# A change to a kernel

A Trainium2 kernel in raw Bass. Each change is traced through the code before it is run; then its result is given, and at the end why.

## The inputs

From the reference program:

~~~python
D_MODEL = 1024
BATCH = 1
SEQ = 256
DEPTH = 1
HG_HEADS = 8
HG_KEY_DIM = 128
HG_VAL_DIM = D_MODEL // HG_HEADS
HG_KEY = HG_HEADS * HG_KEY_DIM
HG_VAL = HG_HEADS * HG_VAL_DIM
HG_CHUNK = 64
SG_GROUPS = 8
SG_GROUP_DIM = 64
SG_WIDTH = SG_GROUPS * SG_GROUP_DIM
SG_CHUNK = 128
FFN_HIDDEN = ((8 * D_MODEL // 3 + 255) // 256) * 256
PLE_DIM = 256
EPS = 1e-6
IN_SPLITS = (HG_KEY, HG_KEY, HG_KEY, HG_VAL, HG_VAL, SG_WIDTH, SG_WIDTH, D_MODEL, D_MODEL)
N_IN = HG_KEY * 3 + HG_VAL * 2 + SG_WIDTH * 2 + D_MODEL * 2
HEAD_DIM_A = 64
N_HEADS_A = 8
WIDTH_A = N_HEADS_A * HEAD_DIM_A
DILATED_BRANCHES = ((128, 1), (512, 4), (2048, 16))
N_HEADS_B = 8
QK_NOPE_DIM = 64
QK_ROPE_DIM = 32
V_HEAD_DIM = 64
QK_HEAD_DIM_B = QK_NOPE_DIM + QK_ROPE_DIM
Q_LORA_RANK = 768
KV_LORA_RANK = 256
WIDTH_B = N_HEADS_B * V_HEAD_DIM
ROPE_THETA = 10000.0
MIX_WIDTH = WIDTH_A + WIDTH_B
D_FF = 4 * D_MODEL
REL_BUCKETS = 32
REL_MAX_DIST = 2048
Q_BLOCK = 128
IN_WIDTH = sum(IN_SPLITS_2)
def setup_inputs(seed=0):
    out = dict(first_inputs(seed))
    for name, value in second_inputs(seed + 1).items():
        if name != "x":
            out[name + "_2"] = value
    return out
def setup_inputs(seed=0):
    import zlib
    import numpy as np
    out = dict(_drawn_inputs(seed))
    spreads = {}
    factors = {'sg_ln_b': 5.306,
     'norm_mix_g_2': 5.322,
     'qnorm_a_g_2': 8.0,
     'knorm_a_g_2': 8.0,
     'cq_norm_g_2': 8.0,
     'ckv_norm_g_2': 8.0,
     'qnorm_b_g_2': 8.0,
     'knorm_b_g_2': 8.0,
     'norm_ffn_g_2': 5.669}
    for name, (base, spread) in spreads.items():
        noise = np.random.default_rng([zlib.crc32(name.encode()), seed]).standard_normal(out[name].shape)
        drawn = base * np.exp(spread * noise) if base else spread * noise
        out[name] = __import__('jax').numpy.asarray(drawn.astype(out[name].dtype))
    for name, factor in factors.items():
        out[name] = (out[name] * factor).astype(out[name].dtype)
    return out
~~~

## The kernel

This version passes the check below. Parts that the changes do not touch are left out, as marked.

~~~python
from contextlib import ExitStack
import numpy as np
import concourse.bass as bass
from concourse import mybir
F32 = mybir.dt.float32
F32R = mybir.dt.float32r
I32 = mybir.dt.int32
ALU = mybir.AluOpType
ACT = mybir.ActivationFunctionType
AX = mybir.AxisListType.X
P = 128
T = 256
D = 1024
DT = D // P
UNIT = 2048
RING = 3
SLOTS = 4
# ... lines 18 to 23 left out
U_ZV, U_ZU = 0, 2
U_Q = (4, 10)
U_ZI, U_GA, U_ZG, U_GB = 16, 20, 24, 28
U_WB, U_WA, U_WOUT, U_PLE = 32, 34, 38, 42
U_F1 = 43
PAIRS1 = FFN // 256
U_PG = U_F1 + 3 * PAIRS1
U_CQ = U_PG + 4
U_CKV, U_KA, U_KR, U_QA = U_CQ + 3, U_CQ + 4, U_CQ + 6, U_CQ + 7
U_VA, U_UK, U_UQ = U_CQ + 9, U_CQ + 11, U_CQ + 12
U_WO = U_UQ + 3
# ... lines 35 to 40 stand in the diff
GATE_BANKS, UP_BANKS = (0, 1), (2, 7)
ENTRY_BANKS = ((0, 2), (3, 4), (1, 7))
SHARED = (3, 4, 5)
B_BANKS = ((2, 7), (3, 4))
MERGED_BANKS = (5, 6, 3, 4)
HEADS_BANK = (7,) * 7 + (4,)
PLE_EARLY = 6
QUERY_BANKS = ((0, 1), (2, 0))
VB_BANKS = (2, 6)
TURN_BANKS = (1, 1, 0, 0)
PAR = {}
# ... lines 52 to 85 left out
def fill_counts():
    before, count = [], [0] * RING
    for u in range(UNITS):
# ... lines 89 to 105 left out
TOKEN = dict(mo=(2, 0, 1, 7), ff=(3, 4, 5, 6), out=(3, 4, 5, 6))
# ... lines 107 to 124 left out
def first_piece(i):
    if i < 8:
        return i // 4, slice(512 * (i % 4), 512 * (i % 4) + 512)
    return 2, slice(1024 * (i - 8), 1024 * (i - 8) + 1024)
# ... lines 129 to 178 left out
def build_blocks(nc, w, xT, pT, par, cst, lvl, sgw, sgb, lnr, rel, oneh, maskb, pos, out):
    scratch = nc.dram_tensor("bias_scratch", [HEADS, 512], F32, kind="Internal").ap()
    ctx = ExitStack()
    with ctx:
# ... lines 183 to 185 left out
        def sem(name):
            if name not in sems:
                sems[name] = ctx.enter_context(nc.semaphore(name))
            return sems[name]
        whi = sb("whi", [P, SLOTS, UNIT], F32R)
        with nc.sbuf_tensor("raw", [P, SLOTS, UNIT], F32) as raw:
            pass
        wlo = sb("wlo", [P, SLOTS, UNIT], F32R)
        xx = sb("xx", [P, 20, 2, T], F32R)
        xh, xl = xx[:, :, 0, :], xx[:, :, 1, :]
# ... lines 196 to 213 left out
        ps = [ctx.enter_context(nc.psum_tensor(f"ps{b}", [P, 512], F32)) for b in range(8)]
        def view(at, tiles, inner=T):
            return work[:, at * T:(at + tiles) * T].rearrange("p (n t) -> p n t", t=inner)
        def columns(half):
            return slice(512 * half, 512 * half + 512)
        def by_rows_part(v, slot, k):
            return v[:, slot, :].rearrange("p (n k c) -> p n k c", n=4, k=4)[:, :, k, :]
# ... lines 221 to 268 left out
        wtile = work[:, 0:P]
# ... lines 270 to 277 left out
        otok, r2 = view(40, 8, D), nt[:, 2, 0:2]
# ... lines 279 to 318 left out
        def _(sp):
            for k, pieces in enumerate(PIECES):
                sp.dma_start(x[:, 2 * k:2 * k + 2, :], xT[:, 2 * k:2 * k + 2, :]).then_inc(sem(f"x_in{k}"), 16)
                for i in pieces:
                    u, cols = first_piece(i)
                    if reused(i):
                        sp.wait_ge(sem(PIECE_SIGNALS[i]), 16)
                    sp.dma_start(raw[:, u, cols], w[stored(u)][:, cols]).then_inc(sem(PIECE_SIGNALS[i]), 16)
            for u in range(3, UNITS):
                if u >= SLOTS:
                    sp.wait_ge(sem("unit_used"), u + 1 - SLOTS)
                if by_rows(u):
                    first, half = row_pair(u)
# ... lines 332 to 347 left out
            sp.wait_ge(sem("out_sent"), 16 * len(OUT_PARTS))
        @block.gpsimd
        def _(pool):
            nc.gpsimd.memset(half_s[:, :], -0.5).then_inc(sem("half"), 1)
            pool.wait_ge(sem("half"), 1)
# ... lines 353 to 367 left out
            def keys_update(g, lv):
                half = 1 << (lv - 1)
# ... lines 370 to 375 left out
                for d in range(2):
                    pair = decay(g, d, lv - 1).rearrange("p (n two) -> p n two", two=2)
                    v = G[g]["K"][d].rearrange("p h (n two w) -> p (h n) two w", two=2, w=half)[:, :, d, :]
                    ins = nc.gpsimd.tensor_tensor(v, v, pair[:, :, 1 - d:2 - d].broadcast_to([P, n, half]), ALU.mult)
# ... lines 380 to 423 left out
            def rotate(g, t):
# ... lines 425 to 428 left out
                for half in range(2):
                    other = qtok[:, t, 4 * g:4 * g + 4, 80 - 16 * half:96 - 16 * half]
                    sines = qrope[:, t:t + 1, 32 + 16 * half:48 + 16 * half].broadcast_to([P, 4, 16])
                    nc.gpsimd.tensor_tensor(turn_b[:, :, 16 * half:16 * half + 16], other, sines, ALU.mult).then_inc(sem("rot"), 1)
                pool.wait_ge(sem("rot"), 3 * n)
                nc.gpsimd.tensor_tensor(q_, turn_a, turn_b, ALU.add).then_inc(sem("q_rot"), 1)
# ... lines 435 to 448 left out
        def _(act):
            A = nc.scalar.activation
            def split_hi(u):
                slot = u % SLOTS
                act.wait_ge(sem(f"raw_in{slot}"), raw_count(u))
# ... lines 454 to 460 left out
            def filled(u):
                act.wait_ge(sem("unit_used"), u + 1)
# ... lines 463 to 482 left out
            def first_hi(i):
                u, cols = first_piece(i)
                act.wait_ge(sem(PIECE_SIGNALS[i]), 32 if reused(i) else 16)
                A(whi[:, u, cols], raw[:, u, cols], ACT.Copy).then_inc(sem(split_signal("hi", i)[0]), 1)
# ... lines 487 to 498 left out
            act.wait_ge(sem("half"), 1)
# ... lines 500 to 518 left out
            def hgrn_act(kind, g, lv):
                H = G[g]
                if kind == "level" and lv in (0, 8):
                    act.wait_ge(sem(f"lv_mm{g}"), lv + 1)
                    for s in range(2):
                        cols = (s if lv == 0 else 1 - s) * P
# ... lines 525 to 553 left out
            for u in range(4, 32):
# ... lines 555 to 594 left out
                elif u < U_GA:
                    if (u - U_ZI) % 2 == 1:
                        filled(u)
                        half = (u - U_ZI) // 2
# ... lines 599 to 621 left out
            def tile_square(name, b):
                A(ysq[:, b, :], ps[TOKEN[name][b]][:, :], ACT.Square, accum_out=ffsum[:, b:b + 1]).then_inc(sem("norm_sq"), 1)
# ... lines 624 to 691 left out
            for b in range(4):
                if b < 3:
                    act.wait_ge(sem("ff_bank"), b + 1)
                else:
                    filled(U_PG - 1)
# ... lines 697 to 705 left out
            for m in range(4):
                u = U_PG + m
                filled(u)
# ... lines 709 to 720 left out
            def keys_evac_tok():
                filled(U_KA + 1)
# ... lines 723 to 726 left out
            def queries_evac_tok():
                filled(U_QA + 1)
# ... lines 729 to 761 left out
            filled(U_KR)
# ... lines 763 to 778 left out
            act.wait_ge(sem("half"), 1)
            A(warm[:, :], half_s[:, 0:1], ACT.Exp)
            def softmax_exp(p, ahead_of_last=None):
# ... lines 782 to 785 left out
                for hh in range(2):
                    for s in range(2):
                        sl = slice(0, P) if s == 0 else slice(P, 384)
# ... lines 789 to 805 left out
            def keys_copy(t):
                if t == 0:
                    act.wait_ge(sem("uk_mm"), 1)
                else:
                    filled(U_UK)
                src = ps[1 + t][:, :].rearrange("p (h c) -> p h c", c=64)
                hs = slice(HEADS * t, HEADS * t + HEADS)
# ... lines 813 to 821 left out
            def queries_evac(g):
                if g == 0:
                    act.wait_ge(sem("uq_mm"), 1)
                else:
                    filled(U_UQ + 2)
# ... lines 827 to 833 left out
            filled(U_VA + 1)
# ... lines 835 to 886 left out
            def relu_pair(j, u, bank):
                act.wait_ge(sem("unit_used"), u + 1)
                if j >= 1:
                    act.wait_ge(sem("hid2_y"), j)
                A(silu, ps[bank][:, :], ACT.Relu).then_inc(sem("relu"), 1)
            relu_pair(0, U_F2, 5)
            hidden_hi(0, "hid2", 8, 0)
            split_hi(U_F2 + RING)
            for j in range(1, PAIRS2):
                u = U_F2 + 2 * j - 1
                low_copy(u, 0, lows[j % 2])
                ahead(u)
                low_copy(u, 1, lows[j % 2])
                hidden_hi(j, "hid2", 8 + 2 * (j % 3), j % 3)
                ahead(u + 1)
# ... lines 902 to 911 stand in the diff
        @block.vector
        def _(dve):
            V = nc.vector
            chained = [0]
            def count(ins):
                chained[0] += 1
                ins.then_inc(sem("dve_chain"), 1)
            def link(ins):
                count(ins)
                dve.wait_ge(sem("dve_chain"), chained[0])
            def split_lo(u):
                dve.wait_ge(sem("hi_ready"), u + 1)
                lo, full, hi = (part_of(v, u) for v in (wlo, raw, whi))
# ... lines 925 to 928 left out
            def ahead(u):
                if u + RING < UNITS:
# ... lines 931 to 934 left out
            def norm_factors(name, n, w=2):
                dve.wait_ge(sem("norm_stats"), before("st", name) + 1)
                V.tensor_scalar(eps_s[:, 0:w], ps[7][:, 0:w], EPS, None, ALU.add).then_inc(sem("eps_added"), 1)
                dve.wait_ge(sem("rtok"), n + 1)
                V.tensor_copy((rx if w == 2 else rxc)[:, :, :], rtok[:, n, 0:w].unsqueeze(2).broadcast_to([P, w, P])).then_inc(sem("norm_factors"), 1)
            def fold(sq):
                for n in (4, 2, 1):
                    ins = V.tensor_tensor(sq[:, 0:n, :], sq[:, 0:n, :], sq[:, n:2 * n, :], ALU.add)
# ... lines 943 to 945 left out
            def fold_pair(sq, k):
                if k:
                    link(V.tensor_tensor(sq[:, 0:2, :], sq[:, 0:2, :], sq[:, 2 * k:2 * k + 2, :], ALU.add))
                if k == 3:
                    V.tensor_tensor(sq[:, 0, :], sq[:, 0, :], sq[:, 1, :], ALU.add).then_inc(sem("folded"), 1)
            def gained_lo(name, gain, dst, k):
                dve.wait_ge(sem("act_hi"), before("hi", name) + k + 1)
                for t in (2 * k, 2 * k + 1):
                    ins = V.scalar_tensor_tensor(xl[:, dst + t, :], x[:, t, :], col(gain, t), xh[:, dst + t, :].bitcast(F32),
# ... lines 955 to 958 left out
            def scaled(u, dst):
                dve.wait_ge(sem("unit_used"), u + 1)
# ... lines 961 to 963 left out
            V.memset(wtile, 1.0).then_inc(sem("warm_set"), 1)
            V.memset(mean_s[:, :], 1.0 / D).then_inc(sem("warm_set"), 1)
            dve.wait_ge(sem("par_in"), 16)
            def first_lo(i):
                u, cols = first_piece(i)
                name, n = split_signal("hi", i)
                dve.wait_ge(sem(name), n)
                V.tensor_tensor(wlo[:, u, cols], raw[:, u, cols], whi[:, u, cols].bitcast(F32), ALU.subtract)\
                    .then_inc(sem(split_signal("lo", i)[0]), 1)
            def first_sum(k):
                dve.wait_ge(sem("norm_sq"), k + 1)
                link(V.tensor_tensor(sq1[:, 0:2, :], sq1[:, 0:2, :], sq1[:, 2 * k:2 * k + 2, :], ALU.add))
            for k, pieces in enumerate(PIECES):
                dve.wait_ge(sem(f"x_in{k}"), 16)
                gained_lo("n1", "mix_pre", 0, k)
                for i in pieces:
# ... lines 980 to 982 left out
                    if i == 7:
                        first_sum(2)
                        first_sum(3)
                        V.tensor_tensor(sq1[:, 0, :], sq1[:, 0, :], sq1[:, 1, :], ALU.add).then_inc(sem("folded"), 1)
# ... lines 987 to 994 left out
            V.tensor_scalar(lb[:, 2, :], lb[:, 0, :], -1.0, 1.0, ALU.mult, ALU.add).then_inc(sem("lb"), 1)
# ... lines 996 to 1004 left out
            V.tensor_scalar(rs[:, 4:6], mv[:, :, 1], EPS, None, ALU.add).then_inc(sem("vn"), 1)
# ... lines 1006 to 1010 left out
            for s in range(2):
                V.scalar_tensor_tensor(vn[:, s, :], zv[:, s, :], rs[:, 8 + s:9 + s], lnr_s[:, 1, :], ALU.mult, ALU.add)\
# ... lines 1013 to 1018 left out
            def tree_update(g, lv):
                half = 1 << (lv - 1)
                pairs = [decay(g, d, lv - 1).rearrange("p (n two) -> p n two", two=2) for d in range(2)]
                n = 4 * T // (2 * half)
                for d in range(2):
                    v = G[g]["Q"][d].rearrange("p h (n two w) -> p (h n) two w", two=2, w=half)[:, :, 1 - d, :]
                    last = V.tensor_tensor(v, v, pairs[d][:, :, d:d + 1].broadcast_to([P, n, half]), ALU.mult)
# ... lines 1026 to 1033 left out
            def hgrn_dve(kind, g, lv):
                H = G[g]
                if kind == "ksum":
                    V.tensor_tensor(H["ksum"], H["K"][0], H["K"][1], ALU.add).then_inc(sem("ksum"), 1)
# ... lines 1038 to 1056 left out
            def heads_sums(g):
# ... lines 1058 to 1060 left out
                V.tensor_scalar(sums, sums, 1.0 / P, EPS, ALU.mult, ALU.add).then_inc(sem("tile_eps"), 1)
# ... lines 1062 to 1068 left out
            def heads_lo_turned(j):
                dve.wait_ge(sem("act_hi"), before("hi", "a") + j + 1)
                for h in (2 * j, 2 * j + 1):
                    ins = V.scalar_tensor_tensor(xl[:, 8 + h, :], ps[3 + j][:, (h % 2) * T:(h % 2 + 1) * T], col("hg_norm", h),
                                                 xh[:, 8 + h, :].bitcast(F32), ALU.mult, ALU.subtract)
                ins.then_inc(sem("act_lo"), 1)
            for u in range(2, 32):
                if u == U_ZU:
                    pass
                elif u < U_Q[0]:
                    scaled(u, zu[:, 2 * (u - U_ZU):2 * (u - U_ZU) + 2, :])
                elif u == U_Q[1]:
                    pass
                elif u < U_ZI:
# ... lines 1083 to 1114 left out
                if u == 5:
                    for b in range(2):
# ... lines 1117 to 1119 left out
                        link(V.tensor_tensor(o4, ps[3 + b][:, :].rearrange("p (j s t) -> p j s t", j=2, s=2), s2, ALU.add))
# ... lines 1121 to 1127 left out
                if u == 7:
                    dve.wait_ge(sem("b_hi"), 1)
                    V.tensor_tensor(xl[:, 16:20, :], bout, xh[:, 16:20, :].bitcast(F32), ALU.subtract).then_inc(sem("b_lo"), 1)
            def merged_lo(j):
                dve.wait_ge(sem("act_hi"), before("hi", "m") + j + 1)
                V.tensor_tensor(xl[:, 2 * j:2 * j + 2, :], two(ps[MERGED_BANKS[j]][:, :]),
                                xh[:, 2 * j:2 * j + 2, :].bitcast(F32), ALU.subtract).then_inc(sem("act_lo"), 1)
            def b_gated(n):
                for s in range(2):
                    if s == 0:
                        dve.wait_ge(sem("mixer_half"), n + 1)
                    else:
                        dve.wait_ge(sem("unit_used"), U_WB + n + 1)
# ... lines 1141 to 1143 left out
            def a_gated(n):
                for s in range(2):
# ... lines 1146 to 1148 left out
                    else:
                        dve.wait_ge(sem("unit_used"), u + 1)
                    cols = ga[:, s, columns(n)]
                    V.tensor_tensor(cols, cols, ps[u % RING][:, :], ALU.mult).then_inc(sem(f"evac{u % RING}"), 1)
                    evacuated(u)
                    V.tensor_tensor(merged[:, s, columns(n)], mtmp[:, s, columns(n)], cols, ALU.add).then_inc(sem("act_y"), 1)
# ... lines 1155 to 1174 left out
            def tile_mean(name, t):
                dve.wait_ge(sem("norm_sq"), before("sq", STAGE[name]) + SQUARED[name][2 * t + 1])
                link(V.tensor_tensor(ffvar[:, t:t + 1], ffsum[:, 2 * t:2 * t + 1], ffsum[:, 2 * t + 1:2 * t + 2], ALU.add))
                V.tensor_scalar(ffvar[:, t:t + 1], ffvar[:, t:t + 1], 1.0 / D, EPS, ALU.mult, ALU.add).then_inc(sem("tile_eps"), 1)
            def tile_residual(name, gain, m):
                if m % 2 == 0:
                    dve.wait_ge(sem("tile_turned"), TURNS[name] + m // 2 + 1)
                V.scalar_tensor_tensor(x[:, m, :], ps[TURNED[name][m // 2]][:, (m % 2) * T:(m % 2 + 1) * T], col(gain, m),
                                       x[:, m, :], ALU.mult, ALU.add).then_inc(sem(name + "_x"), 1)
            dve.wait_ge(sem("p_hi"), 1)
            V.tensor_tensor(xl[:, 16:18, :], pT_s, xh[:, 16:18, :].bitcast(F32), ALU.subtract).then_inc(sem("p_lo"), 1)
# ... lines 1186 to 1205 left out
            def gate_scaled(u, bank):
                dve.wait_ge(sem("unit_used"), u + 1)
# ... lines 1208 to 1279 left out
            for m in range(4):
# ... lines 1281 to 1288 left out
                V.tensor_tensor(x[:, 2 * m:2 * m + 2, :], x[:, 2 * m:2 * m + 2, :],
                                two(gtmp), ALU.add).then_inc(sem("pg_x"), 1)
# ... lines 1291 to 1300 left out
            def factor_input(name, src, a, n, width):
                if width:
                    V.tensor_scalar(ms[:, a:a + n], src, float(width), float(width * EPS), ALU.mult, ALU.add).then_inc(sem(name + "_eps"), 1)
                else:
                    V.tensor_scalar(ms[:, a:a + n], src, EPS, None, ALU.add).then_inc(sem(name + "_eps"), 1)
            def logits_row(p):
# ... lines 1307 to 1311 left out
                for hh in range(2):
# ... lines 1313 to 1316 left out
                    for s, (r, sl) in enumerate(((r0, slice(0, P)), (r1, slice(P, 384)))):
                        if p < 4:
                            ins = V.scalar_tensor_tensor(L[:, sl], ps[3 + hh][:, sl], rh[:, r:r + 1], tab[s], ALU.mult, ALU.subtract)
# ... lines 1320 to 1337 left out
            def heads_lo(p):
                dve.wait_ge(sem("head_mh"), p + 1)
                V.tensor_tensor(xl[:, 8 + p, :], ps[HEADS_BANK[p]][:, 0:T], xh[:, 8 + p, :].bitcast(F32), ALU.subtract)\
# ... lines 1341 to 1346 left out
            for m in range(4):
# ... lines 1348 to 1354 left out
                if m in (1, 2):
                    link(V.tensor_tensor(sqc[:, 0:2, :], sqc[:, 0:2, :], sqc[:, 2 * m:2 * m + 2, :], ALU.add))
                if m >= 2:
                    t = 0 if m == 2 else 6
                    V.tensor_tensor(sqc[:, t, :], sqc[:, t, :], sqc[:, t + 1, :], ALU.add).then_inc(sem("c_folded"), 1)
# ... lines 1360 to 1363 left out
            def dilated_sums(part):
# ... lines 1365 to 1367 left out
                V.tensor_scalar(sums, sums, *((1.0, 64 * EPS), (1.0 / 64, EPS))[part], ALU.mult, ALU.add).then_inc(sem("sa_eps"), 1)
# ... lines 1369 to 1378 left out
            def latents(i):
                k = LATENTS[i]
                for t in (2 * k, 2 * k + 1):
                    gain = col("cq", t) if t < 6 else col("ckv", t - 6)
                    ins = V.scalar_tensor_tensor(yc[:, t, :], c8[:, t, :], gain, bcs2[:, t // 6, :], ALU.mult, ALU.mult)
# ... lines 1384 to 1387 left out
            def latents_lo(i):
                k = LATENTS[i]
                dve.wait_ge(sem("act_hi"), before("hi", "c") + i + 1)
                V.tensor_tensor(xl[:, 2 * k:2 * k + 2, :], yc[:, 2 * k:2 * k + 2, :], xh[:, 2 * k:2 * k + 2, :].bitcast(F32),
# ... lines 1392 to 1415 left out
            link(V.tensor_scalar(c_, a_, 1.0 / (2 * np.pi), 12582912.0, ALU.mult, ALU.add))
            link(V.tensor_scalar(c_, c_, 12582912.0, None, ALU.subtract))
            for part in TWO_PI:
                link(V.scalar_tensor_tensor(a_, c_, -part, a_, ALU.mult, ALU.add))
            lim = 3.1415925
            V.tensor_scalar(r_, a_, lim, -lim, ALU.min, ALU.max).then_inc(sem("ang"), 1)
            link(V.tensor_scalar(a_, a_, float(np.pi / 2), None, ALU.add))
            link(V.tensor_scalar(c_, a_, float(np.pi), -2 * float(np.pi), ALU.is_gt, ALU.mult))
            link(V.tensor_tensor(a_, a_, c_, ALU.add))
# ... lines 1425 to 1443 left out
            def keys_factor():
                dve.wait_ge(sem("krt"), 2)
                V.tensor_tensor(krt_a, kraw, krope[:, :, 0:32], ALU.mult)
                for half in range(2):
                    ins = V.tensor_tensor(krt_b[:, :, 16 * half:16 * half + 16], kraw[:, :, 16 - 16 * half:32 - 16 * half],
                                          krope[:, :, 32 + 16 * half:48 + 16 * half], ALU.mult)
                link(ins)
                link(V.tensor_tensor(krt, krt_a, krt_b, ALU.add))
                link(V.tensor_scalar(rs[:, 16:18], rs[:, 16:18], 96 * EPS, None, ALU.add))
                for t in range(2):
                    m = ms[:, 32 + HEADS * t:32 + HEADS * (t + 1)]
                    ins = V.tensor_scalar(m, m, rs[:, 16 + t:17 + t], 1.0 / 96, ALU.add, ALU.mult)
# ... lines 1456 to 1458 left out
            def keys_norm():
# ... lines 1460 to 1462 left out
                for t in range(2):
                    hs = slice(HEADS * t, HEADS * t + HEADS)
                    ins = V.tensor_tensor(ktok[:, hs, 64:96], krt[:, t:t + 1, :].broadcast_to([P, HEADS, 32]),
# ... lines 1466 to 1469 left out
            def queries_factor(g):
# ... lines 1471 to 1473 left out
                V.tensor_scalar(sums, sums, 96 * EPS, None, ALU.add).then_inc(sem("sq_eps"), 1)
            def add_wo(m, bank):
                V.tensor_tensor(x[:, 2 * m:2 * m + 2, :], x[:, 2 * m:2 * m + 2, :], two(ps[bank][:, :]), ALU.add)\
# ... lines 1477 to 1503 left out
            dve.wait_ge(sem("unit_used"), U_WO + 1)
# ... lines 1505 to 1509 left out
            dve.wait_ge(sem("unit_used"), U_WO + 2)
# ... lines 1511 to 1524 left out
            dve.wait_ge(sem("unit_used"), U_WO + 3)
# ... lines 1526 to 1531 left out
            dve.wait_ge(sem("unit_used"), U_WO + 4)
# ... lines 1533 to 1536 left out
            def relu_square(j, slot_h, slot):
# ... lines 1538 to 1540 left out
                V.tensor_tensor(hid[slot_h], two(silu),
                                two(ps[slot][:, :]), ALU.mult).then_inc(sem("hid2_y"), 1)
# ... lines 1543 to 1553 left out
            for j in range(1, PAIRS2):
                u0 = U_F2 + 2 * j - 1
                square_wide(j, u0, j % 3)
                if j == 1:
                    dve.wait_ge(sem("norm_stats"), before("st", "n6") + 1)
                    V.tensor_scalar(eps_s[:, 0:2], ps[7][:, 0:2], EPS, None, ALU.add).then_inc(sem("eps_added"), 1)
                ahead(u0)
                hidden_lo(j, j % 3, "hid2", 8)
                ahead(u0 + 1)
                if j == PAIRS2 - 3:
                    dve.wait_ge(sem("rtok"), 5)
# ... lines 1565 to 1570 stand in the diff
        @block.tensor
        def _(pe):
            mm = nc.tensor.matmul
            def mm3(out, slot, at, tile, start, stop, width=P, skip=False):
                hi = whi[:, slot, at:at + width]
                mm(out, hi, xh[:, tile, :], start=start, stop=False, skip_group_check=skip)
                mm(out, hi, xl[:, tile, :], start=False, stop=False, skip_group_check=skip)
                return mm(out, wlo[:, slot, at:at + width], xh[:, tile, :], start=False, stop=stop, skip_group_check=skip)
            def arrived(u):
                pe.wait_ge(sem("lo_ready"), u + 1)
            def bank_free(u, b):
                if FILLS[u][b]:
                    pe.wait_ge(sem(f"evac{b}"), FILLS[u][b])
            def used(ins):
                ins.then_inc(sem("unit_used"), 1)
            def first_unit(u, base, x_name, b=None):
# ... lines 1587 to 1591 left out
                for pair in range(4):
                    blocks = [(m, k) for k in (2 * pair, 2 * pair + 1) for m in range(2)]
                    pe.wait_ge(sem("act_hi"), before("hi", x_name) + pair + 1)
                    for m, k in blocks:
                        w = slice((8 * m + k) * P, (8 * m + k + 1) * P)
                        mm(o[m], whi[:, u % SLOTS, w], xh[:, base + k, :], start=k == 0 and m == 0, stop=False, skip_group_check=True)
                        mm(o[m], wlo[:, u % SLOTS, w], xh[:, base + k, :], start=False, stop=False, skip_group_check=True)
                    pe.wait_ge(sem("act_lo"), before("lo", x_name) + pair + 1)
                    for m, k in blocks:
                        w = slice((8 * m + k) * P, (8 * m + k + 1) * P)
                        last = mm(o[m], whi[:, u % SLOTS, w], xl[:, base + k, :], start=False, stop=k == 7, skip_group_check=True)
                used(last)
            def two_tiles(u, base, x_name=None, between=None, beside=None):
                arrived(u)
                bank_free(u, u % RING)
                for m in range(2):
                    if between and m:
                        between()
                    for k in range(8):
                        if x_name and m == 0 and k % 4 == 0:
                            pe.wait_ge(sem("act_lo"), before("lo", x_name) + k // 4 + 1)
                        last = mm3(ps[u % RING][:, m * T:(m + 1) * T], u % SLOTS, (8 * m + k) * P, base + k, k == 0, k == 7)
                        if beside:
                            beside(8 * m + k)
                used(last)
            def token_major(u0, base, x_name=None, between=None, inside=None, beside=None, rows=False, half=None):
                for n in range(2):
                    u = u0 + n
                    arrived(u)
                    for s in range(2):
# ... lines 1622 to 1626 left out
                        for k in range(4):
                            t = base + 4 * n + k
                            if x_name and s == 0 and k % 2 == 0:
                                pe.wait_ge(sem("act_lo"), before("lo", x_name) + 2 * n + k // 2 + 1)
                            xs = slice(s * P, (s + 1) * P)
                            wc = slice(512 * k, 512 * k + 512)
                            wh, wl = (by_rows_part(v, u % SLOTS, k) if rows else v[:, u % SLOTS, wc] for v in (whi, wlo))
                            first, end = n == 0 and k == 0, n == 1 and k == 3
                            mm(o, xh[:, t, xs], wh, start=first, stop=False)
                            if beside:
                                beside(24 * n + 12 * s + 3 * k)
                            mm(o, xl[:, t, xs], wh, start=False, stop=False)
                            if beside:
                                beside(24 * n + 12 * s + 3 * k + 1)
                            last = mm(o, xh[:, t, xs], wl, start=False, stop=end)
                            if beside:
                                beside(24 * n + 12 * s + 3 * k + 2)
                        if half and (n, s) == (1, 0):
                            last.then_inc(sem(half), 1)
                        if inside and (n, s) == (1, 0):
                            inside()
                    used(last)
# ... lines 1649 to 1667 left out
            def first_products(i):
                u, cols = first_piece(i)
                o = [ps[(U_ZV + s) % RING][:, :] for s in range(2)]
                xs = [slice(s * P, (s + 1) * P) for s in range(2)]
# ... lines 1672 to 1674 left out
                for s in range(2):
                    mm(o[s], xh[:, i, xs[s]], whi[:, u, cols], start=i == 0, stop=False)
                pe.wait_ge(sem("act_lo"), i // 2 + 1)
                for s in range(2):
                    mm(o[s], xl[:, i, xs[s]], whi[:, u, cols], start=False, stop=False)
                name, n = split_signal("lo", i)
                pe.wait_ge(sem(name), n)
                for s in range(2):
                    last = mm(o[s], xh[:, i, xs[s]], wlo[:, u, cols], start=False, stop=i == 7)
                return last
            def first_parts(u, base, inside=None):
                bank_free(u, u % RING)
                pe.wait_ge(sem("first_hi" if u == U_ZU else "hi_ready"), split_signal("hi", 8)[1] if u == U_ZU else u + 1)
                w = lambda m, k: slice((8 * m + k) * P, (8 * m + k + 1) * P)
                o = [ps[u % RING][:, m * T:(m + 1) * T] for m in range(2)]
                blocks = [(m, k) for m in range(2) for k in range(8)]
                for m, k in blocks:
                    if u == U_ZU and m and k == 0:
                        pe.wait_ge(sem("hi_ready"), u + 1)
                    mm(o[m], whi[:, u % SLOTS, w(m, k)], xh[:, base + k, :], start=m == 0 and k == 0, stop=False, skip_group_check=True)
                    mm(o[m], whi[:, u % SLOTS, w(m, k)], xl[:, base + k, :], start=False, stop=False, skip_group_check=True)
                    if inside and m and k == 0:
                        inside()
                arrived(u)
                for m, k in blocks:
# ... lines 1700 to 1707 stand in the diff
                    used(last)
            inside, behind = hgrn_schedule()
            def spatial_mix(b):
                pe.wait_ge(sem("sgw_in"), 32)
                pe.wait_ge(sem("vn"), 4)
                for j in (2 * b, 2 * b + 1):
                    for s in range(2):
                        for e in range(2):
                            g = 2 * j + e
                            c = (j % 2) * T + s * P
                            last = mm(ps[3 + b][64 * e:64 * e + 64, c:c + P], vn[:, s, g * 64:g * 64 + 64],
# ... lines 1719 to 1723 left out
            def hgrn_pe(kind, g, lv):
                H = G[g]
                if kind == "level":
                    banks = [ps[level_bank(g, lv, s)] for s in range(2)]
                    if lv == 0:
                        pe.wait_ge(sem("ksum"), g + 1)
                        pe.wait_ge(sem("b_out"), 1)
                        for s in range(2):
                            for h in range(4):
                                for c in range(4):
                                    ts = slice(s * P + 32 * c, s * P + 32 * c + 32)
                                    last = paired(banks[s], 32, c, h, c, H["ksum"][:, h, ts], H["q"][:, h, ts])
                    elif lv <= 7:
# ... lines 1737 to 1786 left out
            for u in range(U_ZU, U_WB):
                if U_ZI <= u < U_GA:
                    if (u - U_ZI) % 2 == 0:
                        token_major(u, 0, between=lambda u=u: [hgrn_pe(*step) for step in behind.get(u, ())])
                        continue
                elif u >= U_GA:
                    if u % 2 == 0:
# ... lines 1794 to 1803 left out
                        continue
                else:
                    steps = [lambda step=step: hgrn_pe(*step) for step in inside.get(u, ())]
                    if u in (U_ZU, U_ZU + 1):
                        first_parts(u, 0, first_norm if u == U_ZU else first_bc)
                        continue
# ... lines 1810 to 1818 left out
            for n in range(2):
# ... lines 1820 to 1823 left out
                for s in range(2):
                    xs = slice(s * P, (s + 1) * P)
                    o = ps[B_BANKS[n][s]][:, :]
                    for k in range(4):
                        wh, wl = (by_rows_part(v, u % SLOTS, k) for v in (whi, wlo))
                        mm(o, xh[:, 16 + k, xs], wh, start=k == 0, stop=False)
                        mm(o, xl[:, 16 + k, xs], wh, start=False, stop=False)
                        last = mm(o, xh[:, 16 + k, xs], wl, start=False, stop=k == 3)
                    if s == 0:
                        last.then_inc(sem("mixer_half"), 1)
                used(last)
# ... lines 1835 to 1842 left out
            token_major(U_WA, 8, "a", rows=True, half="mixer_half")
            token_major(U_WA + 2, 8, between=lambda: merged_turned(0), rows=True, half="mixer_half")
            def token_down(name, slot, base, b, kk, first, end):
                s, c = divmod(b, 2)
                xs = slice(s * P, (s + 1) * P)
                wc = slice(1024 * kk + 512 * c, 1024 * kk + 512 * c + 512)
                o = ps[TOKEN[name][b]][:, :]
                mm(o, xh[:, base + kk, xs], whi[:, slot, wc], start=first, stop=False, skip_group_check=True)
                mm(o, xl[:, base + kk, xs], whi[:, slot, wc], start=False, stop=False, skip_group_check=True)
                return mm(o, xh[:, base + kk, xs], wlo[:, slot, wc], start=False, stop=end, skip_group_check=True)
# ... lines 1853 to 1855 left out
            def mixed(s, c, k):
                slot = (U_WOUT + 2 * c) % SLOTS
                wh, wl = (v[:, slot:slot + 2, :].rearrange("p u (n k c) -> p u n k c", n=2, k=8)[:, :, :, k, :] for v in (whi, wlo))
                xs = slice(s * P, (s + 1) * P)
                o = ps[TOKEN["mo"][2 * s + c]][:, :]
                mm(o, xh[:, k, xs], wh, start=k == 0, stop=False, skip_group_check=True)
                mm(o, xl[:, k, xs], wh, start=False, stop=False, skip_group_check=True)
                return mm(o, xh[:, k, xs], wl, start=False, stop=k == 7, skip_group_check=True)
            arrived(U_WOUT)
            arrived(U_WOUT + 1)
            for n in range(2):
                for s in range(2):
                    if n == 0:
                        bank_free(U_WOUT, TOKEN["mo"][2 * s])
# ... lines 1870 to 1875 left out
            last.then_inc(sem("unit_used"), 2)
            arrived(U_WOUT + 2)
            arrived(U_WOUT + 3)
            bank_free(U_WOUT, TOKEN["mo"][1])
# ... lines 1880 to 1884 left out
            last.then_inc(sem("unit_used"), 2)
# ... lines 1886 to 1890 left out
            def ple_late():
                for m in range(PLE_EARLY, 8):
                    o = ps[2][:, (m % 2) * T:(m % 2 + 1) * T]
                    for k in range(2):
                        at = slice((2 * (m - PLE_EARLY) + k) * P, (2 * (m - PLE_EARLY) + k + 1) * P)
                        wh, wl = (v.rearrange("p n t -> p (n t)")[:, at] for v in (ple_hi, ple_lo))
                        mm(o, wh, xh[:, 16 + k, :], start=k == 0, stop=False)
                        mm(o, wh, xl[:, 16 + k, :], start=False, stop=False)
# ... lines 1899 to 1921 left out
            used(ple_part(range(4, PLE_EARLY)))
            def wide_tiles(u, base, between=None, low=None):
                for m in range(2):
# ... lines 1925 to 1927 left out
                    w = lambda k: slice((8 * m + k) * P, (8 * m + k + 1) * P)
                    if m == 0:
                        for k in range(8):
                            mm(o[:, :], whi[:, u % SLOTS, w(k)], xx[:, base + k, :, :], start=k == 0, stop=False)
                        if low:
                            low()
                        for k in range(8):
                            last = mm(o[:, 0:T], wlo[:, u % SLOTS, w(k)], xh[:, base + k, :], start=False, stop=k == 7)
                    else:
                        for k in range(8):
                            mm(o[:, 0:T], wlo[:, u % SLOTS, w(k)], xh[:, base + k, :], start=k == 0, stop=False, skip_group_check=True)
                        for k in range(8):
                            last = mm(o[:, :], whi[:, u % SLOTS, w(k)], xx[:, base + k, :, :], start=False, stop=k == 7, skip_group_check=True)
# ... lines 1941 to 2050 left out
            for s in range(2):
# ... lines 2052 to 2054 left out
                for k in range(2):
                    xs = slice(s * P, (s + 1) * P)
                    wc = slice(1024 + 512 * k, 1536 + 512 * k)
                    mm(ps[b][:, :], xh[:, 6 + k, xs], whi[:, u % SLOTS, wc], start=k == 0, stop=False)
                    mm(ps[b][:, :], xl[:, 6 + k, xs], whi[:, u % SLOTS, wc], start=False, stop=False)
                    last = mm(ps[b][:, :], xh[:, 6 + k, xs], wlo[:, u % SLOTS, wc], start=False, stop=k == 1)
            used(last)
# ... lines 2062 to 2098 left out
            def pv(p):
# ... lines 2100 to 2105 left out
                for part in range(3):
                    for hh in range(2):
# ... lines 2108 to 2110 left out
                        hv = slice(64 * h, 64 * h + 64)
                        if part == 0:
                            mm(o[:, 0:P], v[:, 0, hv], PT[:, 0:P], start=True, stop=True)
                        elif part == 1:
# ... lines 2115 to 2123 left out
            def keys_turned(half):
                pe.wait_ge(sem("k_n"), 1)
                pe.wait_ge(sem("head_l"), 16 + 4 * half)
                for j in (2 * half, 2 * half + 1):
# ... lines 2128 to 2134 left out
            for t in range(2):
                b = 1 + t
                pe.wait_ge(sem(f"evac{b}"), FILLS[U_UK][b])
                for k in range(2):
                    xs = slice(t * P, (t + 1) * P)
                    wh, wl = (keys_part(v).rearrange("p (h k) c -> p h k c", k=2)[:, :, k, :] for v in (whi, wlo))
                    mm(ps[b][:, :], xh[:, 6 + k, xs], wh, start=k == 0, stop=False)
                    mm(ps[b][:, :], xl[:, 6 + k, xs], wh, start=False, stop=False)
                    last = mm(ps[b][:, :], xh[:, 6 + k, xs], wl, start=False, stop=k == 1)
                if t == 0:
                    last.then_inc(sem("uk_mm"), 1)
            used(last)
            rope_turned()
            def queries(i):
                g, part = divmod(i, 3)
                for k in (2 * part, 2 * part + 1):
# ... lines 2151 to 2157 left out
                    for t in range(2):
# ... lines 2159 to 2164 left out
                        xs, wc = slice(t * P, (t + 1) * P), slice(384 * at, 384 * at + 384)
                        mm(o, xh[:, k, xs], whi[:, u % SLOTS, wc], start=k == 0, stop=False)
                        mm(o, xl[:, k, xs], whi[:, u % SLOTS, wc], start=False, stop=False)
                        last = mm(o, xh[:, k, xs], wlo[:, u % SLOTS, wc], start=False, stop=k == 5)
                    if (g, k) == (0, 5):
                        last.then_inc(sem("uq_mm"), 1)
                    elif at == len(QUERY_STEPS[n]) - 1:
                        used(last)
# ... lines 2173 to 2225 left out
            used(wo_part(0, 3, range(4), (1, 2)))
# ... lines 2227 to 2232 left out
            used(wo_part(1, 3, (2, 3), (0, 1)))
# ... lines 2234 to 2252 left out
            used(wo_part(2, 3, (2, 3), (2, 0)))
            wo_part(3, 2, range(4), (1, 3))
            wo_part(3, 3, (0, 1), (1, 3)).then_inc(sem("wo_bank"), 1)
            used(wo_part(3, 3, (2, 3), (1, 3)))
# ... lines 2257 to 2260 left out
            def ffn2_step(j, u):
# ... lines 2262 to 2264 left out
                used(wide_tiles(u, 0, between=stats_read if j == 2 else None))
                pe.wait_ge(sem("lo_ready"), u + 2)
                pe.wait_ge(sem("hid2_lo"), j)
                for kk in range(2):
                    for b in range(4):
                        last = token_down("out", (u + 1) % SLOTS, 8 + 2 * ((j - 1) % 3), b, kk, j == 1 and kk == 0, False)
                used(last)
            def out_turned(i):
                s, m, n, bank = OUT_PARTS[i]
                pe.wait_ge(sem("out_scaled"), i + 1)
                for k in range(n):
                    last = nc.tensor.transpose(ps[bank][:, k * P:(k + 1) * P], otok[:, s, (m + k) * P:(m + k + 1) * P], ident)
                last.then_inc(sem("out_turned"), 1)
            for j in range(1, PAIRS2):
                ffn2_step(j, U_F2 + 2 * j - 1)
                if j == 1:
# ... lines 2281 to 2298 stand in the diff
    k, n = m.shape[0] // P, m.shape[1] // P
    return m.reshape(k, P, n, P).transpose(1, 2, 0, 3).reshape(P, n * k, P)
def _row_blocks(m):
    k, n = m.shape[0] // P, m.shape[1] // P
    return m.reshape(k, P, n, P).transpose(1, 0, 2, 3).reshape(P, n * k, P)
def _wide(m):
    k = m.shape[0] // P
    return m.reshape(k, P, 512).transpose(1, 0, 2).reshape(P, k * 4, P)
def _weights(a):
    f = lambda n: np.asarray(a[n], np.float32) if a[n].ndim == 2 else np.asarray(a[n][0], np.float32)
# ... lines 2309 to 2333 left out
    for j in range(PAIRS2):
# ... lines 2335 to 2337 left out
    parts.append(_row_blocks(ff2[256 * (PAIRS2 - 1):]))
    full = np.concatenate(parts, axis=1).reshape(P, UNITS, UNIT)
# ... lines 2340 to 2401 left out
~~~

## The check

Each version is built for the chip and then run in the instruction-level simulator with its race detector on. The run must end, and the outputs must be finite and agree with the reference within bounds. A version can fail by a data race, a semaphore race, a deadlock, NaN or inf, wrong values, a read of memory that it has not written, or a refusal by the build. The simulator fills memory that was never written with NaN and refuses most reads of bytes that still belong to an earlier tile.

## Change 1, to the kernel above

~~~diff
--- before.py
+++ after.py
@@ -35,6 +35,7 @@
 U_F2 = U_WO + 4
 PAIRS2 = FFN2 // 256
 UNITS = U_F2 + 2 * PAIRS2
+LAST_BANK = 4
 OUT_PARTS = ((0, 0, 4, 0), (0, 4, 4, 1), (1, 0, 4, 2), (1, 4, 2, 7), (1, 6, 2, 3))
 WIDE1 = range(1, PAIRS1)
 WIDE2 = range(1, PAIRS2)
@@ -902,10 +903,11 @@
             act.wait_ge(sem("r2"), 1)
             for i, (s, m, n, _) in enumerate(OUT_PARTS):
                 b = 2 * s + m // 4
-                if b < 3:
-                    act.wait_ge(sem("out_bank"), b + 1)
-                elif m == 4:
-                    filled(UNITS - 1)
+                if (b, m) == (3, 6):
+                    continue
+                act.wait_ge(sem("out_bank"), b + 1)
+                if b == 3:
+                    n = 4
                 at = m % 4 * P
                 A(otok[:, s, m * P:(m + n) * P], ps[TOKEN["out"][b]][:, at:at + n * P], ACT.Copy, scale=r2[:, s:s + 1])\
                     .then_inc(sem("out_scaled"), 1)
@@ -1565,6 +1567,11 @@
                     V.tensor_tensor(r2, rtok[:, 4, 0:2], rtok[:, 4, 0:2], ALU.mult).then_inc(sem("r2"), 1)
             dve.wait_ge(sem("wo_x"), 8)
             for i, (s, m, n, bank) in enumerate(OUT_PARTS):
+                if i == 3:
+                    dve.wait_ge(sem("out_scaled"), 4)
+                    dve.wait_ge(sem("unit_used"), UNITS)
+                    cols = otok[:, 1, 3 * T:4 * T]
+                    V.scalar_tensor_tensor(cols, ps[LAST_BANK][:, 0:T], r2[:, 1:2], cols, ALU.mult, ALU.add).then_inc(sem("out_scaled"), 1)
                 dve.wait_ge(sem("out_turned"), i + 1)
                 xs = x[:, m:m + n, s * P:(s + 1) * P]
                 V.tensor_tensor(xs, xs, ps[bank][:, 0:n * P].rearrange("p (n t) -> p n t", t=P), ALU.add).then_inc(sem("out_ready"), 1)
@@ -1700,8 +1707,8 @@
                     last = mm(o[m], wlo[:, u % SLOTS, w(m, k)], xh[:, base + k, :], start=False, stop=k == 7, skip_group_check=True)
                 used(last)
             pe.wait_ge(sem("warm_set"), 2)
-            for n in range(11):
-                mm(ps[6 - n // 4][:, (n % 4) * P:(n % 4 + 1) * P], wtile, wtile, start=True, stop=True)
+            for n in range(44):
+                mm(ps[6 - n // 16][:, 32 * (n % 16):32 * (n % 16) + 32], wtile, wtile[:, 0:32], start=True, stop=True)
             for i in range(8):
                 last = first_products(i)
                 if i in ENDS_UNIT:
@@ -2281,18 +2288,26 @@
                     norm_stats("n6", sq3)
             arrived(UNITS - 1)
             pe.wait_ge(sem("hid2_lo"), PAIRS2)
-            for b in range(4):
+            slot, base = (UNITS - 1) % SLOTS, 8 + 2 * ((PAIRS2 - 1) % 3)
+            for b in range(3):
                 for kk in range(2):
-                    last = token_down("out", (UNITS - 1) % SLOTS, 8 + 2 * ((PAIRS2 - 1) % 3), b, kk, False, kk == 1)
-                if b < 3:
-                    last.then_inc(sem("out_bank"), 1)
-                else:
-                    used(last)
-                if b == 2:
-                    out_turned(0)
-                    out_turned(1)
-            for i in range(2, len(OUT_PARTS)):
-                out_turned(i)
+                    last = token_down("out", slot, base, b, kk, False, kk == 1)
+                last.then_inc(sem("out_bank"), 1)
+                if b:
+                    out_turned(b - 1)
+            def last_columns(half, o, start):
+                xs = slice(P, 2 * P)
+                for kk in range(2):
+                    wc = slice(1024 * kk + 512 + T * half, 1024 * kk + 512 + T * half + T)
+                    mm(o, xh[:, base + kk, xs], whi[:, slot, wc], start=start and kk == 0, stop=False, skip_group_check=True)
+                    mm(o, xl[:, base + kk, xs], whi[:, slot, wc], start=False, stop=False, skip_group_check=True)
+                    last = mm(o, xh[:, base + kk, xs], wlo[:, slot, wc], start=False, stop=kk == 1, skip_group_check=True)
+                return last
+            last_columns(0, ps[TOKEN["out"][3]][:, 0:T], False).then_inc(sem("out_bank"), 1)
+            out_turned(2)
+            used(last_columns(1, ps[LAST_BANK][:, 0:T], True))
+            out_turned(3)
+            out_turned(4)
 def _tiles(v):
     return v.reshape(-1, P).T
 def _channel_blocks(m):
~~~

### Trace

1. Hunks in order.
   - Constants: adds `LAST_BANK = 4`.
   - ACT tail: part i=4 is skipped. Part i=3 waits on `out_bank` instead of `filled(UNITS - 1)` and copies four blocks of bank 6 to `otok`.
   - DVE tail: before part 3, waits on `out_scaled` and `unit_used`, then one `scalar_tensor_tensor` from bank 4 into `otok[:, 1, 768:1024]`, which increments `out_scaled`.
   - PE warm-up: 11 matmuls of 128 columns become 44 of 32, in banks 6, 5, 4.
   - PE tail: the last b=3 product splits into two 256-column halves, in bank 6 and bank 4. `out_turned` calls are moved, and `out_bank` gets a fourth increment.

2. Warm-up. `ps[6 - n // 16][:, 32 * (n % 16):...+32]` runs n=0 (bank 6, columns 0:32), n=15 (bank 6, 480:512), n=16 (bank 5, 0:32) and n=43 (bank 4, 352:384). The old loop reached bank 4, columns 0:384 with n=8..10, so the footprint is equal. The stationary operand is [128,128], the moving one `wtile[:, 0:32]`, the output [128,32], so shapes agree. All of `wtile` is written by the memset behind `warm_set`, and `pe.wait_ge(sem("warm_set"), 2)` stands. Every one has `start=True`, so nothing accumulates. More `has_written` bits end up clear in each bank, because each start clears the bank. Data that a later group needs is not taken from this loop, whose results are scratch. The first fill of those banks is partly in left-out lines; the visible later groups open with start on their first product.

3. Column arithmetic of the split. `token_down` for b=3 has s=1, c=1, weight columns 1024kk+512 to 1024kk+1024, and tokens 128:256. `last_columns` uses `slice(P, 2 * P)` and 1024kk+512+256·half, 256 wide. Half 0 at kk=1 is 1536:1792 and half 1 at kk=1 is 1792:2048, the end of the unit. `slot` and `base` are the old expressions. All three hi/lo products are present in each half.

4. Does half 0 keep the earlier sum in bank 6? `last_columns(0, ps[6][:, 0:T], False)` gives start=False on every product, so it adds to the partial sum. Columns 256:512 of bank 6 keep the sum of the earlier pairs without the last one. Those columns never get a `stop`. The Trainium skill on PSUM says `last_mm` has no observable effect and that a synchronised read of a partial sum is allowed. The products carry `skip_group_check=True`.

5. Half 1 writes bank 4, which is `TOKEN["out"][1]`, the home of b=1. Can it overwrite b=1 before ACT reads it? PE order is b=0; b=1, `out_turned(0)`; b=2, `out_turned(1)`; half 0; `out_turned(2)`; half 1. `out_turned(1)` waits `out_scaled` ≥ 2, which ACT's copy of bank 4 (i=1) raises on completion. The read has therefore landed before half 1 is issued. `start and kk == 0` is true only on the first matmul, so the bank's bits are cleared once and the remaining five products accumulate over stale data that the first overwrote. Correct.

6. ACT trips. i=0: b=0, waits 1, bank 3. i=1: b=1, waits 2, bank 4. i=2: b=2, waits 3, bank 5. i=3: (s=1, m=4), b=3, waits `out_bank` ≥ 4, n=4, at=0, copies bank 6 columns 0:512 into `otok[:, 1, 512:1024]`. i=4 is skipped. Increments of `out_bank` come from b=0, 1, 2 and half 0, making 4. All four are on PE in order. While ACT reads bank 6, PE writes banks 2 and 4, so no bank is shared. ACT raises `out_scaled` to exactly 4.

7. DVE addition. At i=3 it waits `out_scaled` ≥ 4, so ACT's write of columns 768:1024 is complete, and `unit_used` ≥ UNITS, which is raised by half 1's last matmul. `cols` = 3·256 to 4·256, the channels of m=6 and 7. It computes ps[4]·r2[:,1:2] + cols, so the result is (earlier sum + last pair)·r2, the old value up to rounding. One input is PSUM and one SBUF, which is legal on VectorE. `r2` was written by DVE itself; is that same-engine read ordered? ACT waits `r2` ≥ 1 before its copies, and DVE then waits on ACT's `out_scaled`, so the chain covers it. PE next writes banks 7 and 3, not 4.

8. Can `out_scaled`, now incremented by two engines, make a semaphore race? DVE's increment follows its wait for 4, so the order is fixed: 1..4 from ACT, 5 from DVE. PE waits 4 for `out_turned(3)` and 5 for `out_turned(4)`. Value 4 is only reached by ACT's fourth, and 5 only by DVE's. No wait is met by alternative increments.

9. Does `out_turned(3)` race with DVE's write of `otok`? Part 3 is (1, 4, 2, 7): it reads `otok` columns 512:768. DVE touches 768:1024. Part 4 is (1, 6, 2, 3): it reads 768:1024 only after `out_scaled` ≥ 5. Disjoint or ordered.

10. Targets of the moved transposes. `out_turned(0)` writes bank 0 earlier than before, but after `pe.wait_ge(sem("hid2_lo"), PAIRS2)`, so the last hidden pair has been evacuated. Banks 1 and 2 follow the same wait. Bank 7 follows that wait too. Bank 3 was read by ACT at i=0. DVE reads banks 0, 1, 2, 7, 3 after `out_turned` 1..5, each in a bank PE no longer writes.

11. Is there a cycle? PE's `out_turned(0)` needs ACT i=0, which needs `out_bank` 1 and `r2`, both already issued. `out_turned(2)` needs ACT i=2, satisfied by `out_bank` 3. Half 1 needs nothing more. DVE at i=3 needs ACT's fourth copy and half 1, both ahead of `out_turned(3)` on PE. `out_turned(4)` needs DVE, which needs nothing from `out_turned(3)` for its addition. `unit_used` still gets one increment for the last unit. No cycle.

12. Weighing: no step leaves a fault. The riskiest new access is half 1's start into bank 4 over b=1's result; it is closed by `pe.wait_ge(sem("out_scaled"), i + 1)` in `out_turned(1)`. The remaining uncertainty is the left-out first fills after the narrower warm-up and the builder's view of the unstopped half. The forecast is a pass.

Verdict before the run: it passes the check (chance of passing: 88 in 100).

### Result

The version passed the check. It also gave the right result on a Trainium2 chip.

## Why change 1 passed

A near version read memory that it had not written, or went out of bounds:

~~~text
RuntimeError: Attempt to read data for psum tensor ps5 (id: 6) accessed memory that's partially uninitialized
~~~

From that version to this one:

~~~diff
--- before.py
+++ after.py
@@ -1708,6 +1708,6 @@
                 used(last)
             pe.wait_ge(sem("warm_set"), 2)
-            for n in range(59):
-                mm(ps[6 - n // 20][:, 24 * (n % 20):24 * (n % 20) + 24], wtile, wtile[:, 0:24], start=True, stop=True)
+            for n in range(44):
+                mm(ps[6 - n // 16][:, 32 * (n % 16):32 * (n % 16) + 32], wtile, wtile[:, 0:32], start=True, stop=True)
             for i in range(8):
                 last = first_products(i)
~~~

The version holds mainly because the resized warm-up writes the same bytes as the loop it replaces. With `range(44)` and `32 * (n % 16)`, sixteen matmuls fill columns 0:512 of `ps6`, the next sixteen fill `ps5`, and the last twelve fill 0:384 of `ps4`. The old eleven 128-column matmuls left exactly that.

The near version differs only in this loop. With 59 matmuls of 24 columns, twenty per bank, it wrote 0:480 of `ps6` and `ps5`, and 0:456 of `ps4`. Columns 480:512 of `ps5` stayed unwritten by the warm-up. The message reports a read of `ps5` that was "partially uninitialized", so those 32 columns are the likely bytes. The message does not name the reader, and the printed lines do not identify it.

The deciding rule comes from the check and the message: the simulator fills unwritten memory with NaN and stops on such a read. The warm-up is therefore also an initialiser of PSUM, which the code does not say. The near version on a chip is not run.

The other risk is `LAST_BANK = 4`, still holding the result of b=1. `out_turned(1)` waits for `out_scaled` at 2, raised by ACT's copy out of that bank, before `last_columns(1, ...)` starts there.

The trace in hindsight. The forecast was right. Step 2 decided it by showing the equal footprint; step 5 closed the reuse of bank 4.

One statement in step 2 is false, and one is too broad. "Data that a later group needs is not taken from this loop, whose results are scratch": the near version stopped on `ps5` when only this loop differed, so its writes are relied on. "the visible later groups open with start on their first product": `first_parts` has `start=m == 0 and k == 0`, so its second tile opens with start=False, though in `ps[u % RING]`, which is not one of the warm-up's banks.

Step 2 left the first fills to left-out lines. The result settles that doubt, and the doubt in step 12 about the half of bank 6 without a stop.

To carry over. When a PSUM warm-up loop is resized, compute the exact columns it writes in each bank against the old loop, because a later read may depend on those bytes having been written.
